# A change to a kernel

A Trainium2 kernel in Tile. Each change is traced through the code before it is run; then its result is given, and at the end why.

## The inputs

From the reference program:

~~~python
D_MODEL = 1024
BATCH = 1
SEQ = 512
DEPTH = 1
RET_HEADS = 4
RET_DK = 128
RET_DV = 256
RET_CHUNK = 128
SWA_HEADS = 8
SWA_KV_HEADS = 2
SWA_DH = 64
WINDOW = 128
D_FF = 4 * D_MODEL
EPS = 1e-6
RET_QK = RET_HEADS * RET_DK
RET_V = RET_HEADS * RET_DV
SWA_Q = SWA_HEADS * SWA_DH
SWA_KV = SWA_KV_HEADS * SWA_DH
IN_SPLITS = (RET_QK, RET_QK, RET_V, RET_V, SWA_Q, SWA_KV, SWA_KV, D_MODEL, D_MODEL)
D_IN = sum(IN_SPLITS)
SPLIT_IDX = tuple(int(i) for i in np.cumsum(IN_SPLITS)[:-1])
kernel_name = "hybrid_retention_swa_sinks_block"
_drawn_inputs = setup_inputs
def setup_inputs(seed: int = 0) -> dict:
    key = jax.random.key(seed)
    ks = jax.random.split(key, 13)
    f32 = jnp.float32
    def dense(k, fan_in, fan_out):
        return jax.random.normal(k, (DEPTH, fan_in, fan_out), f32) * (fan_in ** -0.5)
    def gain(k):
        return 1.0 + 0.02 * jax.random.normal(k, (DEPTH, D_MODEL), f32)
    return {
        "x": jax.random.normal(ks[0], (BATCH, SEQ, D_MODEL), f32),
        "pre_mix_norm": gain(ks[1]),
        "w_in": dense(ks[2], D_MODEL, D_IN),
        "w_ret_out": dense(ks[3], RET_V, D_MODEL),
        "w_swa_out": dense(ks[4], SWA_Q, D_MODEL),
        "w_out": dense(ks[5], D_MODEL, D_MODEL),
        "sinks": 0.5 * jax.random.normal(ks[6], (DEPTH, SWA_HEADS), f32),
        "post_mix_norm": gain(ks[7]),
        "pre_mlp_norm": gain(ks[8]),
        "w_up": dense(ks[9], D_MODEL, D_FF),
        "w_down": dense(ks[10], D_FF, D_MODEL),
        "post_mlp_norm": gain(ks[11]),
    }
def setup_inputs(seed=0):
    import zlib
    import numpy as np
    out = dict(_drawn_inputs(seed))
    spreads = {}
    factors = {'post_mix_norm': 10.402, 'pre_mlp_norm': 44.528, 'post_mlp_norm': 58.345}
    for name, (base, spread) in spreads.items():
        noise = np.random.default_rng([zlib.crc32(name.encode()), seed]).standard_normal(out[name].shape)
        drawn = base * np.exp(spread * noise) if base else spread * noise
        out[name] = __import__('jax').numpy.asarray(drawn.astype(out[name].dtype))
    for name, factor in factors.items():
        out[name] = (out[name] * factor).astype(out[name].dtype)
    return out
~~~

## The kernel

This version passes the check below. Parts that the changes do not touch are left out, as marked.

~~~python
from contextlib import ExitStack
import numpy as np
import concourse.bass as bass
import concourse.tile as tile
from concourse import mybir
from concourse.masks import make_identity
from concourse._compat import with_exitstack
F32 = mybir.dt.float32
F32R = mybir.dt.float32r
AF = mybir.ActivationFunctionType
ALU = mybir.AluOpType
PSUM = bass.MemoryType.PSUM
P = 128
D_MODEL = 1024
SEQ = 512
NT = SEQ // P
KD = D_MODEL // P
# ... lines 18 to 22 left out
SWA_DH = 64
# ... lines 24 to 35 left out
C_QR, C_KR, C_VR, C_GR, C_QS, C_KS, C_GATE_R = (0, 512, 1024, 2048, 3072, 3584, 3840)
def log_gammas():
    return np.log(1.0 - np.exp2(-5.0 - np.arange(RET_HEADS, dtype=np.float64)))
def decay_table():
    pos = np.arange(P)
    t = np.where(
        pos[None, :] >= pos[:, None],
        np.exp(-log_gammas()[:, None, None] * (pos[:, None] + 1)), 0.0,
    )
    return np.ascontiguousarray((t * RET_DK**-0.5).transpose(1, 0, 2).astype(np.float32))
def chunk_table():
    pos, lg = np.arange(P)[:, None], log_gammas()[None, :]
    t = np.stack([np.exp(lg * (P - 1 - pos)) * RET_DK**-0.5, EPS * np.exp(-2 * lg * (pos + 1))], 1)
    return np.ascontiguousarray(t.astype(np.float32))
def distance_table():
    dist = (np.arange(P)[:, None] + P) - np.arange(2 * P)[None, :]
    return np.where((dist >= 0) & (dist < P), -dist, MASKED).astype(np.float32)
def alibi_slope(head):
    return 2.0 ** (-8.0 / SWA_HEADS * (head + 1))
def pair_blocks(w):
    nk, npair = w.shape[0] // P, w.shape[1] // 256
    t = w.reshape(2, nk // 2, P, npair, 2, P).transpose(3, 2, 4, 0, 1, 5)
    return np.ascontiguousarray(
        np.stack([t[:, :, 1, 1], t[:, :, 1, 0], t[:, :, 0, 0], t[:, :, 0, 1]], 2)
    )
def down_blocks(w):
    t = w.reshape(4, 4, 2, P, 2, 512).transpose(2, 4, 0, 3, 1, 5)
    return np.ascontiguousarray(t)
def wide_blocks(w):
    return np.ascontiguousarray(w.reshape(2, 4, P, 2, 512).transpose(3, 0, 2, 1, 4))
def query_key_pairs(w):
    return np.concatenate(
        [w[:, c + h * RET_DK : c + (h + 1) * RET_DK]
         for h in PAIRED for c in (C_QR, C_KR)], 1
    )
def f(ap):
    return ap.bitcast(F32)
@with_exitstack
def block_kernel(ctx, tc, x, xT, pre_mix, w_in, w_qk, w_v, w_g, w_gate, w_ret, w_swa, w_out, sinks, post_mix,
# ... lines 75 to 81 stand in the diff
    small = ctx.enter_context(tc.tile_pool(name="small", bufs=4))
    def bank(shape, name="ps"):
        return psum.tile(shape, F32, tag="ps", name=name)
    def pad(pool, size, name="pad"):
        pool.tile([P, size // 4], F32, name=name, bufs=1)
    ident = const.tile([P, P], F32, name="ident")
    make_identity(nc, ident)
    mhalf = const.tile([P, 4], F32, name="mhalf")
    nc.vector.memset(mhalf, -0.5)
    early = const.tile([P, 4], F32, name="early")
    qscale = const.tile([P, SWA_HEADS // 2], F32, name="qscale")
# ... lines 93 to 98 left out
    pad(const, 96)
    nc.scalar.mul(early, mhalf, 1.0)
    def rstd_of(sumsq, n, scale):
        ms = small.tile([P, 4], F32, name="ms")
        r = small.tile([P, 4], F32, name="rstd")
        nc.vector.tensor_scalar(ms[:, :n], sumsq, scale, EPS, op0=ALU.mult, op1=ALU.add)
        last["rstd"] = nc.gpsimd.tensor_tensor(r[:, :n], ms[:, :n], mhalf[:, :n], op=ALU.pow)
        return r
    last = {}
    def split(hi, lo, src):
        last["hi"] = nc.scalar.copy(hi, src)
        last["prior"] = last.get("split")
        last["split"] = nc.vector.tensor_tensor(lo, src, f(hi), op=ALU.subtract)
    def raw_tile(shape):
        return stream.tile(shape, F32, name="raw", tag="raw", bufs=2)
# ... lines 114 to 119 left out
    def parts(src, shape, front=False):
        hi, lo = place("whi", shape, front), place("wlo", shape, front)
        split(hi, lo, src)
        return hi, lo
    def load_feature_pair(w, c0):
        nk = w.shape[0] // P
        raw = raw_tile([P, nk, 256])
        nc.sync.dma_start(raw, w[:, c0 : c0 + 256].rearrange("(k p) c -> p k c", p=P))
        return [parts(raw[:, :, b * P : (b + 1) * P], [P, nk, P]) for b in range(2)]
    def load_blocks(w, cols):
        raw = raw_tile([P, 2, KD, P])
# ... lines 131 to 133 left out
    def block_parts(raw):
        return [parts(raw[:, b], [P, KD, P], True) for b in range(2)]
    def load_moving(w, r0, nr, c0, width):
        raw = raw_tile([P, nr, width])
        nc.sync.dma_start(
            raw, w[r0 * P : (r0 + nr) * P, c0 : c0 + width].rearrange("(k p) c -> p k c", p=P)
        )
        return moving_parts(raw)
    def moving_parts(raw, after=None):
        nr, width = raw.shape[1], raw.shape[2]
        h = nr // 2
        tiles = [parts(raw[:, :h, :], [P, h, width], True)]
        with ExitStack() as queue:
            if after:
                queue.enter_context(tc.issue_after(after.ins))
            tiles.append(parts(raw[:, h:, :], [P, h, width], True))
        return [(tiles[k // h][0][:, k % h, :], tiles[k // h][1][:, k % h, :]) for k in range(nr)]
    def mm3(ps, a, b, first, last, more=False):
        (ah, al), (bh, bl) = a, b
        nc.tensor.matmul(ps, ah, bh, start=first, stop=False, skip_group_check=more)
        nc.tensor.matmul(ps, ah, bl, start=False, stop=False, skip_group_check=more)
        return nc.tensor.matmul(ps, al, bh, start=False, stop=last, skip_group_check=more)
    later = []
    def wino_pool(stack, side="left"):
        return stack.enter_context(tc.tile_pool(name="wx", bufs=1, side=side))
    def wino_tokens(b11, b12, b21, b22, f, dst):
        f11, f12, f21, f22 = f
        nc.vector.tensor_tensor(f11, f11, f12, op=ALU.subtract)
        nc.vector.tensor_tensor(f12, f22, f12, op=ALU.subtract)
        nc.vector.scalar_tensor_tensor(f22, f22, -1.0, f11, op0=ALU.mult, op1=ALU.subtract)
        nc.vector.scalar_tensor_tensor(f21, f22, -1.0, f21, op0=ALU.mult, op1=ALU.subtract)
        split(dst[0][:, 0], dst[1][:, 0], f11)
        split(dst[0][:, 2], dst[1][:, 2], f12)
        split(dst[0][:, 1], dst[1][:, 1], f22)
        later.append(lambda: split(dst[0][:, 3], dst[1][:, 3], f21))
        sums = [tuple(d[:, i] for d in dst) for i in range(4)]
        return {"11": b11, "21": b21, "22": b22, "t1": sums[0], "t2": sums[1],
                "t3": sums[2], "t4": sums[3]}
    def wino_sums(pool, w, bufs=2):
        return sums_into(pool.tile([P, 2, 4, P], F32, name="rs", bufs=bufs), w)
    def sums_into(rs, w):
        last["sums"] = nc.sync.dma_start(rs, w[:, 1:3])
        with ExitStack() as queue:
            if "tokens" in last:
                queue.enter_context(tc.issue_after(last["tokens"].ins))
            nc.gpsimd.dma_start(rs, w[:, 0:2], accum_op=ALU.add)
        return rs
    def wino_load(w):
        raw = raw_tile([P, 3, 4, P])
        nc.sync.dma_start(raw[:, 0:2], w[:, 2:4])
        nc.sync.dma_start(raw[:, 2], w[:, 0])
        return raw
    def wino_weights(wx, rs, raw, px=None, places=None):
        a11, a12, a22 = raw[:, 0], raw[:, 1], raw[:, 2]
        def two(t, i, j):
            return {i: tuple(a[:, 0] for a in t), j: tuple(a[:, 1] for a in t)}
        w = two(parts(raw[:, :2], [P, 2, 4, P]), "11", "12")
        yield w
        w.update(two(parts(rs, [P, 2, 4, P]), "s1", "s3"))
        nc.vector.tensor_tensor(rs[:, 0], rs[:, 0], a11, op=ALU.add)
        last["sum"] = nc.vector.tensor_tensor(rs[:, 1], rs[:, 0], a12, op=ALU.add)
        yield w
        p24 = places[0] if places else [
            (px or wx).tile([P, 2, 4, P], F32R, name=f"p24{i}") for i in range(2)
        ]
        split(p24[0], p24[1], rs)
        w.update(two(p24, "s2", "s4"))
        yield w
        with tc.issue_after(last["hi"].ins):
            p22 = places[1] if places else [
                wx.tile([P, 4, P], F32R, name=f"p22{i}") for i in range(2)
            ]
            split(p22[0], p22[1], a22)
        w["22"] = tuple(p22)
        yield w
    def wino_first(steps):
        return list(steps)[-1]
    def wino_product(ps, a, b, first=True):
        for k in range(4):
            mm3(
                ps, tuple(o[:, k] for o in a), tuple(o[:, k] for o in b),
                first and k == 0, k == 3, not first,
            )
    def entry(ps, left, right):
        nc.tensor.matmul(ps, f(left), f(right), start=True, stop=True)
    def wino_pair(wx, a, b, out, then=None, enter=False, behind=None):
        both = bank([P, 2, 256], "wino")
        chain = both[:, 0]
        p25 = bank([P, 2, 256], "wino")
        p3 = bank([P, 256], "wino")
        def product(ps, x, y, first=True):
            wino_product(ps, a[x], b[y], first)
        if enter:
            entry(both[:, 1, :ENTRY], a["11"][0][:, 0], b["11"][0][:, 0, :ENTRY])
        product(chain, "11", "11")
        steps = nxt = None
        with ExitStack() as queue:
            if behind:
                queue.enter_context(tc.issue_after(behind.ins))
            last["chain"] = nc.scalar.copy(out[:, 0], chain)
        with tc.issue_after(last["chain"].ins):
            if then:
                steps = then()
                nxt = next(steps)
            while later:
                later.pop()()
        product(p25[:, 0], "12", "21")
        nc.vector.tensor_tensor(out[:, 0], p25[:, 0], out[:, 0], op=ALU.add)
        product(chain, "s2", "t2", False)
        product(p3, "s4", "22")
        last["chain2"] = nc.scalar.copy(out[:, 1], chain)
        with tc.issue_after(last["chain2"].ins):
            nc.vector.tensor_tensor(out[:, 1], p3, out[:, 1], op=ALU.add)
            if steps:
                next(steps)
        product(chain, "s3", "t3", False)
        product(p25[:, 1], "s1", "t1")
        last["chain3"] = nc.scalar.copy(out[:, 3], chain)
        with tc.issue_after(last["chain3"].ins):
            if steps:
                next(steps)
        product(chain, "22", "t4", False)
        nc.vector.tensor_tensor(
            out[:, 1:4:2], out[:, 1:4:2], p25[:, 1:2].to_broadcast([P, 2, 256]), op=ALU.add
        )
        if steps:
            next(steps)
        return nxt, chain
    accpool = ctx.enter_context(tc.tile_pool(name="accpool", bufs=1))
    hctx = ExitStack()
    hpool = hctx.enter_context(tc.tile_pool(name="hpool", bufs=1))
    pad(hpool, 192)
    hT = [hpool.tile([P, KD, SEQ], F32R, name=f"hT{i}") for i in range(2)]
    hsum = [hpool.tile([P, 4, 4, 256], F32R, name=f"hsum{i}") for i in range(2)]
    bctx = ExitStack()
    kvpool = bctx.enter_context(tc.tile_pool(name="kvpool", bufs=1))
    kv = kvpool.tile([P, NT, 256], F32, name="kv")
    sctx = ExitStack()
    side = ctx.enter_context(tc.tile_pool(name="side", bufs=1, side="right"))
    pad(side, 96)
    xTpool = sctx.enter_context(tc.tile_pool(name="xTpool", bufs=1, side="right"))
    xTs = xTpool.tile([P, KD, SEQ], F32, name="xTs", tag="xs")
# ... lines 276 to 278 left out
    xg = [xgpool.tile([P, KD, SEQ], F32R, name=f"xg{i}") for i in range(2)]
# ... lines 280 to 283 left out
    with tc.high_priority(offset=1000):
        nc.vector.memset(ones, 1.0)
    raw_kv = raw_tile([P, KD, 256])
    for k in range(KD):
# ... lines 288 to 290 left out
        nc.sync.dma_start(raw_kv[:, k], w_in[k * P : (k + 1) * P, C_KS : C_KS + 256])
    raw_q = raw_tile([P, KD, 256])
    for i in range(2):
        rows = slice(i * D_MODEL // 2, (i + 1) * D_MODEL // 2)
        nc.sync.dma_start(
            raw_q[:, i * KD // 2 : (i + 1) * KD // 2],
            w_in[rows, C_QS : C_QS + 256].rearrange("(k p) c -> p k c", p=P),
# ... lines 298 to 301 left out
    warm = bank([P, P], "warm")
    for _ in range(WARM):
        nc.tensor.matmul(warm, ones, ones, start=True, stop=True)
    def split_scaled(hi, lo, src, scale):
        nc.scalar.mul(hi, src, scale)
        nc.vector.scalar_tensor_tensor(lo, src, scale, f(hi), op0=ALU.mult, op1=ALU.subtract)
    def xcol(k, t):
        return tuple(a[:, k, t * P : (t + 1) * P] for a in xg)
    kv_ps = [bank([P, 256], "ptok") for _ in range(NT)]
    for k in range(KD):
        halves = (slice(0, 256), slice(256, 512)) if k == 0 else (slice(0, 512),)
        for i, c in enumerate(halves):
            split_scaled(xg[0][:, k, c], xg[1][:, k, c], xTs[:, k, c], gT[:, k : k + 1])
            if i == 0:
                split(wkv[0][:, k], wkv[1][:, k], raw_kv[:, k])
        for t in range(NT):
            mm3(kv_ps[t], xcol(k, t), tuple(a[:, k] for a in wkv), k == 0, k == KD - 1)
    rstd = [None] * NT
    diag = [None] * NT
    def token_factors(t):
        ss = small.tile([P, 2], F32, name="ss", tag="ss", bufs=2)
        if "junk" not in last:
            last["junk"] = accpool.tile([P, D_MODEL], F32, name="junk", tag="acc")
# ... lines 325 to 328 left out
        nc.vector.tensor_scalar(diag[t], ident, rstd[t], None, op0=ALU.mult)
    def norm_input(k):
        nc.vector.scalar_tensor_tensor(
            xTs[:, k], xTs[:, k], gT[:, k : k + 1], R, op0=ALU.mult, op1=ALU.mult
        )
        split(hT[0][:, k], hT[1][:, k], xTs[:, k])
    def quad(a, i, j):
        return a[:, 4 * i : 4 * i + 4, 256 * j : 256 * j + 256]
    def project_block(w, src=hT, amid=None):
        ps = bank([P, SEQ], "pblk")
        for k in range(KD):
            if amid and k == KD // 2:
                amid()
            mm3(
                ps, (w[0][:, k, :], w[1][:, k, :]), tuple(a[:, k, :] for a in src),
# ... lines 344 to 346 left out
    def factor_rows():
        R_ps = bank([P, SEQ], "R")
        for t in range(NT):
            nc.tensor.matmul(R_ps[:, t * P : (t + 1) * P], ones, diag[t], start=True, stop=True)
        R = xgpool.tile([P, SEQ], F32, name="R")
        nc.scalar.copy(R, R_ps)
        return R
    def half_parts(src):
        hi, lo = place("whi", [P, KD, P]), place("wlo", [P, KD, P])
        for i in range(2):
            k = slice(i * KD // 2, (i + 1) * KD // 2)
            split(hi[:, k], lo[:, k], src[:, k])
        return hi, lo
    wq = [half_parts(raw_q[:, :, :P]), parts(raw_q[:, :, P:], [P, KD, P])]
# ... lines 361 to 363 left out
    qs_ps = [project_block(wq[0], xg), project_block(wq[1], xg, lambda: R.append(factor_rows()))]
    R = R[0]
    with tc.issue_after(last["square"].ins):
# ... lines 367 to 369 left out
    dpool = bctx.enter_context(tc.tile_pool(name="dpool", bufs=2))
# ... lines 371 to 376 left out
    def swa_queries(i, ps):
        if i % 2 == 0:
            q_tiles.append(dpool.tile([P, 2, SEQ], F32, name="qs", tag="qs"))
# ... lines 380 to 384 left out
    def swa_scores(b, qs):
# ... lines 386 to 389 left out
        for blk in range(NT):
            k0 = max(blk - 1, 0) * P
            k1 = (blk + 1) * P
            for g in range(2):
                rows = slice(g * SWA_DH, (g + 1) * SWA_DH)
# ... lines 395 to 400 left out
        for g in range(2):
            head = 2 * b + g
            s = dpool.tile([P, NT, 2 * P], F32, name="s", tag="s")
            for bp in range(2):
                ps = banks[bp][g]
                for i in range(2):
                    blk = 2 * bp + i
                    lo = P if blk == 0 else 0
# ... lines 409 to 413 left out
            for blk in range(NT):
                lo = P if blk == 0 else 0
# ... lines 416 to 424 left out
            for blk in range(NT):
                lo = P if blk == 0 else 0
# ... lines 427 to 464 left out
    def ret_keys(kT, h):
        ps = bank([P, NT - 1, P], "ret_k")
# ... lines 467 to 469 left out
        scale = chunk_sb[:, 0, h : h + 1]
# ... lines 471 to 476 left out
        ps = bank([P, NT, P], "ret_s")
# ... lines 478 to 510 left out
    def ret_values(q, pt, states, v, h):
# ... lines 512 to 538 left out
        def scale():
# ... lines 540 to 557 left out
        raw = raw_tile([P, 4, 512])
# ... lines 559 to 561 left out
        both = pool.tile([P, 2, 4, 512], F32, name="acc", **kw)
# ... lines 563 to 567 left out
    def wide(w_, sx, sy, out, late=False):
        def c(i, half, tb):
            return out[:, 2 * half + tb, i * 512 : (i + 1) * 512]
        def product(ps, w, y, first=True):
            for tb in range(2):
                for k in range(4):
                    mm3(
                        ps[tb], tuple(o[:, k, tb * P : (tb + 1) * P] for o in hB[y]), w[k],
                        first and k == 0, k == 3, not first,
                    )
        def two():
            return [bank([P, 512], "wide") for _ in range(2)]
        chain = two()
# ... lines 581 to 650 left out
        ps = bank([P, SEQ])
# ... lines 652 to 680 left out
    def ret_pair(a, b):
        qk = [rpool.tile([P, SEQ], F32, name="qk", tag="qk") for _ in range(2)]
        out = [t[:, i * 256 : (i + 1) * 256] for t in qk for i in range(2)]
        chain, p25, p3 = bank([P, 256], "rpair"), bank([P, 2, 256], "rpair"), bank([P, 256], "rpair")
        def first():
# ... lines 686 to 693 left out
        def second(evict):
            wino_product(chain, a["s3"], b["t3"], False)
            with tc.issue_after(nc.scalar.mul(out[3], chain, -1.0).ins):
                next(evict)
            wino_product(p25[:, 1], a["s1"], b["t1"])
            nc.vector.tensor_tensor(out[1], p25[:, 1], out[1], op=ALU.add)
            nc.vector.tensor_tensor(out[3], out[3], p25[:, 1], op=ALU.subtract)
            wino_product(chain, a["22"], b["t4"], False)
            nc.scalar.mul(out[2], chain, -1.0)
        return first, second, qk
# ... lines 704 to 708 left out
    hB = wino_tokens(
        *(tuple(quad(a, i, j) for a in hT) for i in range(2) for j in range(2)),
        [quad(xTs, i, j) for i in range(2) for j in range(2)], hsum,
    )
    swaT_all = xTpool.tile([P, 2, 4, SEQ], F32R, name="swaT", tag="xs")
    swaT = [swaT_all[:, i] for i in range(2)]
    probs = swa_scores(0, qs[0])
    with tc.issue_after(last["score"].ins):
        later.pop()()
    next(steps)
    for i in range(3):
# ... lines 720 to 723 left out
        if i == 1:
            rs = dpool.tile([P, 2, 4, P], F32, name="rs1", tag="qs")
            qk_sums = {1: sums_into(rs, w_qk[0])}
        if i == 2:
            early_qk = accpool.tile([P, 6, 4, P], F32R, name="early_qk", tag="acc")
# ... lines 729 to 733 left out
    retn_all = accpool.tile([P, 2, NT, 512], F32, name="retn", tag="acc")
    retns = [retn_all[:, i] for i in range(2)]
    scales = []
    for h in range(RET_HEADS):
        if 0 < h < RET_HEADS - 1:
            wqk = load_qk(h + 1)
        with ExitStack() as queue:
            if h and h not in PAIRED:
                queue.enter_context(tc.issue_after(last["block"].ins))
            v = parts(vg[:, :, h * RET_DV : (h + 1) * RET_DV], [P, NT, RET_DV])
# ... lines 744 to 752 left out
        elif h + 1 in PAIRED:
            first, second, (qT, kT) = ret_pair(wqk, hB)
            first()
            if scales:
                with tc.issue_after(last["pair2"].ins):
                    scales.pop()()
# ... lines 759 to 766 left out
        if h == 0:
# ... lines 768 to 770 left out
            wx = wino_pool(gctx)
            pad(wx, 64)
            qk_sums[3] = wino_sums(wx, w_qk[1])
# ... lines 774 to 781 left out
        scales.append(ret_values(q_now, pt, states, v, h))
        if h == RET_HEADS - 1:
            for _ in range(4):
                next(steps)
            with tc.issue_after(last["prior"].ins):
                scales.pop()()
        elif h + 2 >= RET_HEADS or h + 2 not in PAIRED:
            scales.pop()()
        if h + 1 < RET_HEADS:
            qc = [rpool.tile([P, SEQ - P], F32R, name=f"qc{i}", bufs=1) for i in range(2)]
            split(qc[0], qc[1], qT[:, P:])
    rctx.close()
    for _ in steps:
        pass
    xyctx.close()
    for i, t in [(1, t) for t in range(NT)] + [(0, t) for t in range(NT)]:
        r, g = retns[i][:, t], vg[:, t, i * 512 : (i + 1) * 512]
        with ExitStack() as queue:
            if i:
                queue.enter_context(tc.issue_after(last["split"].ins))
            nc.vector.tensor_tensor(r, r, g, op=ALU.mult)
# ... lines 803 to 815 stand in the diff
            mm3(
                ps, tuple(a[:, r, (fb % 2) * P : (fb % 2 + 1) * P] for a in ws),
                tuple(a[:, r, :] for a in swaT), r == 0, r == 3,
            )
        return ps
    def load_swa(bp):
        raw = raw_tile([P, 4, 256])
        nc.sync.dma_start(
            raw, w_swa[:, bp * 256 : (bp + 1) * 256].rearrange("(k p) c -> p k c", p=P)
        )
# ... lines 826 to 862 stand in the diff
                if b == 0:
                    nc.scalar.activation(sg, sg, AF.Sigmoid)
                else:
                    nc.scalar.activation(g[:, 3], g[:, 3], AF.Sigmoid, scale=-1.0)
                    nc.scalar.activation(g[:, 2], g2, AF.Sigmoid, scale=-1.0)
                if name == "s":
# ... lines 869 to 909 stand in the diff
    wpool = wctx.enter_context(tc.tile_pool(name="wpool", bufs=1))
    pad(wpool, 256)
    mctx = ExitStack()
    mpool = mctx.enter_context(tc.tile_pool(name="mpool", bufs=16))
    fctx = ExitStack()
# ... lines 915 to 921 stand in the diff
                w_out[kq * 512 : (kq + 1) * 512, n * 512 : (n + 1) * 512].rearrange(
                    "(k p) c -> p k c", p=P
                ),
            )
            for k2 in range(2):
                sl = slice(kq * 4 + k2 * 2, kq * 4 + k2 * 2 + 2)
                split(wo[n][0][:, sl, :], wo[n][1][:, sl, :], raw[:, k2 * 2 : k2 * 2 + 2, :])
# ... lines 929 to 935 stand in the diff
            lo = mpool.tile([P, SEQ], F32R, name="mlo", tag="m")
            split(hi, lo, sig[2 * bp + b])
            merged.append((hi, lo))
    actx.close()
    sctx.close()
    gpool = ctx.enter_context(tc.tile_pool(name="gpool", bufs=1, side="right"))
    x1 = [gpool.tile([P, D_MODEL], F32, name="x1", bufs=NT) for _ in range(NT)]
    uc = [None] * 3 + [gpool.tile([P, 4, 4, 256], F32, name="uc3")]
    tctx = ExitStack()
    tmp = tctx.enter_context(tc.tile_pool(name="tmp", bufs=3, side="right"))
    fpool = fctx.enter_context(tc.tile_pool(name="fpool", bufs=1))
# ... lines 947 to 949 left out
    nc.sync.dma_start(g_post, post_mix.to_broadcast([P, D_MODEL]))
    nc.sync.dma_start(g_mlp, pre_mlp.to_broadcast([P, D_MODEL]))
    for t in range(NT):
        nc.sync.dma_start(x1[t], x[t * P : (t + 1) * P, :])
    def square_sum(srcs, junk):
        ss = small.tile([P, 2], F32, name="ss2", tag="ss", bufs=2)
        for i, s in enumerate(srcs):
            c = slice(i * 512, (i + 1) * 512)
            nc.scalar.activation(junk[:, c], s, AF.Square, accum_out=ss[:, i : i + 1])
        nc.vector.tensor_add(ss[:, 0:1], ss[:, 0:1], ss[:, 1:2])
        return rstd_of(ss[:, 0:1], 1, 1.0 / D_MODEL)
    h2 = []
    for half in range(2):
# ... lines 963 to 976 stand in the diff
                hn = tmp.tile([P, D_MODEL], F32, name="zg")
                r = square_sum(zs[t], hn)
                zg = tmp.tile([P, D_MODEL], F32, name="zg")
                for n in range(2):
                    c = slice(n * 512, (n + 1) * 512)
                    nc.vector.tensor_tensor(zg[:, c], zs[t][n], g_post[:, c], op=ALU.mult)
                nc.vector.scalar_tensor_tensor(
                    x1[tt], zg, r[:, 0:1], x1[tt], op0=ALU.mult, op1=ALU.add
                )
                r = square_sum([x1[tt][:, :512], x1[tt][:, 512:]], hn)
                nc.vector.scalar_tensor_tensor(hn, x1[tt], r[:, 0:1], g_mlp, op0=ALU.mult, op1=ALU.mult)
                h2.append(hn)
    NH = 2
# ... lines 990 to 993 left out
    uc[0] = accpool.tile([P, 4, 4, 256], F32, name="uc0", tag="acc")
# ... lines 995 to 998 left out
    pad(h2pool, 192)
# ... lines 1000 to 1003 left out
    px = uctx.enter_context(tc.tile_pool(name="px", bufs=1))
    pad(px, 64)
    wx = wino_pool(uctx)
    pctx = ExitStack()
    ppool = pctx.enter_context(tc.tile_pool(name="ppool", bufs=1))
    pad(ppool, 192)
    h2b = [ppool.tile([P, 4, 256], F32R, name=f"h2b{i}") for i in range(2)]
    quads = [
        [tuple(a[:, 0] for a in h2c), tuple(h2b)],
        [tuple(a[:, 1] for a in h2c), tuple(h2d)],
    ]
    h2f = [[uc[3][:, 2 * i + j] for j in range(2)] for i in range(2)]
    def up_half(fp, b, w, half, amid=None):
        both = bank([P, 2, 256], "up")
        ps = both[:, 0]
        if (fp, b, half) == (0, 0, 0):
            entry(both[:, 1, :ENTRY], w[0][:, 0], quads[0][0][0][:, 0, :ENTRY])
        for k in range(KD):
            kw = (k + 4) % KD if b else k
            done = mm3(
                ps, (w[0][:, kw, :], w[1][:, kw, :]),
                tuple(a[:, k % 4] for a in quads[k // 4][half]), k == 0, k == KD - 1,
            )
            if amid and k == 1:
                amid(done.ins)
        dst = uc[fp // 4][:, 2 * b + half, fp % 4]
        nc.scalar.activation(dst, ps, AF.Relu)
        nc.scalar.activation(dst, dst, AF.Square)
    def transpose_h2(half):
        for kp in range(KD // 2):
            ps = bank([P, 2, 256], "tin")
            for k in range(2):
                kk = 2 * kp + k
                for t in range(2):
                    nc.tensor.transpose(
                        ps[:, k, t * P : (t + 1) * P],
                        h2[2 * half + t][:, kk * P : (kk + 1) * P], ident,
                    )
            i, k0 = kp // 2, 2 * (kp % 2)
            hi, lo = quads[i][half]
            if half and kp == KD // 2 - 1:
                rows = h2[2 * half + 1][:, kk * P : (kk + 1) * P]
                entry(bank([P, ENTRY], "entry"), rows, quads[0][0][0][:, 0, :ENTRY])
            split(hi[:, k0 : k0 + 2], lo[:, k0 : k0 + 2], ps)
            nc.scalar.copy(h2f[i][half][:, k0 : k0 + 2], ps)
    held = {}
    def load_up_pair(fp):
        raw = raw_tile([P, 4, 4, P])
        nc.sync.dma_start(raw, w_up[fp])
        return [
            parts(raw[:, q : q + 2].rearrange("p q k c -> p (q k) c"), [P, KD, P]) for q in (2, 0)
        ]
    def first_ups(half, fps, amid=None):
        for fp in fps:
            if half == 0:
                held[fp] = load_up_pair(fp)
            for b in range(2):
                up_half(fp, b, held[fp][b], half, amid if b and fp == NH - 1 else None)
    with tc.high_priority(offset=H2_AHEAD):
        transpose_h2(0)
    h2B = dict(zip(("11", "21", "22"), (quads[0][0], quads[1][0], quads[1][1])))
    h2B.update({f"t{i + 1}": tuple(d[:, i] for d in h2s) for i in range(4)})
    h2_sums, ready = [], {}
    def token_sums(f11, f12, f21, f22, dst):
        def put(i, src):
            split(dst[0][:, i], dst[1][:, i], src)
        def first():
            nc.vector.tensor_tensor(f11, f11, f12, op=ALU.subtract)
            nc.vector.tensor_tensor(f12, f22, f12, op=ALU.subtract)
            nc.vector.scalar_tensor_tensor(f22, f22, -1.0, f11, op0=ALU.mult, op1=ALU.subtract)
            put(1, f22)
        def rest():
            put(2, f12)
            with tc.issue_after(last["sum"].ins):
                nc.vector.scalar_tensor_tensor(
                    f21, f22, -1.0, f21, op0=ALU.mult, op1=ALU.subtract
                )
            with tc.issue_after(ready["hi"].ins), tc.issue_after(ready["split"].ins):
                put(0, f11)
            later.append(lambda: put(3, f21))
        return first, rest
    def second_half(ins):
        with tc.high_priority(offset=CHAIN_AHEAD), tc.issue_after(ins):
# ... lines 1087 to 1120 left out
    def up_pair(fp, a):
        j, i = fp // 4, fp % 4
        r = uc[j][:, :, i]
        a, r2 = wino_pair(
            wx, a, h2B, r, (lambda: up_weights(fp + 1)) if fp < 15 else None,
            behind=ready["hi"] if fp == NH else None,
        )
        def finish():
            for b in range(2):
                rb = r[:, 2 * b : 2 * b + 2]
                if b == 0:
                    nc.scalar.activation(rb, rb, AF.Relu)
                else:
                    nc.scalar.activation(r[:, 3], r[:, 3], AF.Relu, scale=-1.0)
                    nc.scalar.activation(r[:, 2], r2, AF.Relu, scale=-1.0)
                nc.scalar.activation(rb, rb, AF.Square)
            if i == 3:
                nc.vector.tensor_tensor(uc[j][:, 1], uc[j][:, 3], uc[j][:, 1], op=ALU.subtract)
# ... lines 1139 to 1154 left out
    def left(j, q):
        hi, lo = (ring.tile([P, 4, 256], F32R, name=f"left{i}") for i in range(2))
# ... lines 1157 to 1160 left out
    def product(ps, a, b, h, first, last, tb, c=slice(0, 512)):
        for i in (2 * h, 2 * h + 1):
            mm3(
                ps[tb], tuple(o[:, i, tb * P : (tb + 1) * P] for o in a),
                tuple(o[:, i % 2, c] for o in b[h]), first and i == 0, last and i == 3,
            )
# ... lines 1167 to 1184 left out
    ring = ctx.enter_context(tc.tile_pool(name="ring", bufs=2))
# ... lines 1186 to 1188 left out
        with tc.high_priority(offset=LEFT_AHEAD if j == 0 else 0):
# ... lines 1190 to 1243 left out
    for tb in range(2):
        nc.scalar.copy(p1c[tb], p1[tb])
        v = fin.tile([P, 512], F32, name="c", bufs=2)
        nc.vector.tensor_tensor(v, p2[tb], p1c[tb], op=ALU.add)
# ... lines 1248 to 1253 left out
    c2 = dpool2.tile([P, 2, 512], F32, name="c2", tag="rs")
    def step_p6(j):
        if j >= T2_DMA:
            nc.vector.tensor_tensor(tch[j], tch[j], rb[j], op=ALU.add)
        a, b = left(j, 1), right(tch[j])
        t_add(tch[j], 1, 0, j)
        done = nc.vector.tensor_tensor(uc[j][:, 1], uc[j][:, 2], uc[j][:, 1], op=ALU.subtract)
        if j == 0:
            with tc.issue_after(done.ins):
                for tb in range(2):
                    nc.vector.tensor_tensor(p15[tb], p1c[tb], p5[tb], op=ALU.add)
# ... lines 1265 to 1281 left out
    def combine(tb):
        nc.vector.tensor_tensor(p15[tb], p6[tb], p15[tb], op=ALU.subtract)
        nc.vector.tensor_tensor(u3[tb], p6[tb], p1c[tb], op=ALU.subtract)
        nc.vector.tensor_tensor(p1c[tb], p3[tb], p15[tb], op=ALU.add)
        squares(tb, 1, p1c[tb])
        nc.vector.tensor_tensor(u3[tb], p7[tb], u3[tb], op=ALU.add)
        v = c2[:, tb]
        nc.vector.tensor_tensor(v, p7[tb], p15[tb], op=ALU.add)
        squares(2 + tb, 0, v)
        outz[2 + tb] = v
    for j in range(2):
        a, b = left(j, 3), right(tch[j])
        for h in range(2):
            for tb in range(2):
                product(p4, a, b, h, j == 0, j == 1 and tb == 1, tb)
# ... lines 1297 to 1301 left out
    ab.append((left(3, 3), None))
    behind = last["split"].ins
    with tc.issue_after(behind):
        weigh(1, p1c[1])
    ab[1] = (ab[1][0], right(tch[3]))
    with tc.issue_after(last["split"].ins):
        for tb in range(2):
            residual(tb, factor(tb), ((0, outz[tb]), (512, p1c[tb])))
    for j in (2, 3):
        for h in range(2):
            product(p4, *ab[j - 2], h, False, j == 3, 0)
    nc.vector.tensor_tensor(u3[0], p4[0], u3[0], op=ALU.subtract)
# ... lines 1314 to 1316 left out
    with tc.issue_after(behind):
        nc.vector.tensor_tensor(u3[1], p4[1], u3[1], op=ALU.subtract)
    z = junks.tile([P, 512], F32, name="junk2")
    for i in range(2):
        c = slice(i * 256, (i + 1) * 256)
        ps = bank([P, 256], "p4c")
        for j in (2, 3):
            for h in range(2):
                product([None, ps], *ab[j - 2], h, j == 2, j == 3, 1, c)
        nc.vector.tensor_tensor(u3[1][:, c], ps, u3[1][:, c], op=ALU.add)
        if i == 0:
            squares(3, 1, u3[1][:, c])
            nc.vector.tensor_tensor(z[:, c], u3[1][:, c], g_out[:, c], op=ALU.mult)
    junk = junks.tile([P, 512], F32, name="junk2")
    ms = fin.tile([P, 1], F32, name="msf", bufs=6)
    nc.vector.tensor_tensor_reduce(
        junk[:, c], u3[1][:, c], u3[1][:, c], 1.0 / D_MODEL, ms0[3][:, 0:1], ALU.mult, ALU.add,
# ... lines 1334 to 1337 left out
    nc.vector.tensor_tensor(z[:, c], u3[1][:, c], g_out[:, c], op=ALU.mult)
    residual(3, r, ((512, outz[3]), (0, z)))
_INS = ['x', 'xT', 'pre_mix_norm', 'w_in', 'w_qk', 'w_v', 'w_g', 'w_gate', 'w_ret_out', 'w_swa_out', 'w_out', 'sinks', 'post_mix_norm',
        'pre_mlp_norm', 'w_up', 'w_down', 'post_mlp_norm']
def kernel(**inputs):
    import concourse.bacc as bacc
    from concourse.bass_utils import run_bass_kernel_spmd
    nc = bacc.Bacc("TRN2", target_bir_lowering=False, num_devices=1, dynamic_dma_scratch_size=1024)
    arrays, args = {}, []
    w_in = np.asarray(inputs["w_in"])
    inputs = dict(
        inputs, w_in=w_in[:, :, :C_GATE_R],
        xT=np.asarray(inputs["x"])[0].T.reshape(KD, P, SEQ),
        pre_mix_norm=np.asarray(inputs["pre_mix_norm"]).reshape(KD, P).T,
        w_qk=pair_blocks(query_key_pairs(w_in[0])),
# ... lines 1353 to 1358 stand in the diff
    given = [(n, np.ascontiguousarray(inputs[n])) for n in _INS]
    for name, a in given + [("decay", decay_table()), ("chunk", chunk_table()), ("dist", distance_table())]:
        arrays[f"in_{name}"] = a
        args.append(
            nc.dram_tensor(f"in_{name}", a.shape, mybir.dt.from_np(a.dtype), kind="ExternalInput").ap()
        )
    args.append(nc.dram_tensor("out_0", (1, SEQ, D_MODEL), F32, kind="ExternalOutput").ap())
    with tile.TileContext(nc) as tc:
        block_kernel(tc, *args)
    r = run_bass_kernel_spmd(nc, [arrays], core_ids=[0])
    return r.results[0]["out_0"]
~~~

## The check

Each version is built for the chip and then run in the instruction-level simulator with its race detector on. The run must end, and the outputs must be finite and agree with the reference within bounds. A version can fail by a data race, a semaphore race, a deadlock, NaN or inf, wrong values, a read of memory that it has not written, or a refusal by the build. The simulator fills memory that was never written with NaN and refuses most reads of bytes that still belong to an earlier tile. Tile gives a tile its slot at its first write; tiles of one tag take their slots in the order in which the code first writes them, while other ready work may be reordered; a deadlock over slots is found when the kernel is built.

## Change 1, to the kernel above

~~~diff
--- before.py
+++ after.py
@@ -75,7 +75,7 @@
                  pre_mlp, w_up, w_down, post_mlp, decay, chunk, dist, out):
     nc = tc.nc
     x, out = x[0], out[0]
-    w_in, w_ret, w_swa, w_out = (w[0] for w in (w_in, w_ret, w_swa, w_out))
+    w_in, w_swa, w_out = (w[0] for w in (w_in, w_swa, w_out))
     const = ctx.enter_context(tc.tile_pool(name="const", bufs=1))
     stream = ctx.enter_context(tc.tile_pool(name="stream", bufs=4))
     psum = ctx.enter_context(tc.tile_pool(name="psum", bufs=8, space=PSUM))
@@ -803,13 +803,19 @@
         nc.scalar.activation(g, g, AF.Sigmoid)
         nc.vector.tensor_tensor(r, r, g, op=ALU.mult)
     def ret_out(fb):
-        r = retns[fb // 4]
+        r, k = retns[fb // 4], fb % 4
         ps = bank([P, SEQ], "ret_t")
         for t in range(NT):
             nc.tensor.transpose(
-                ps[:, t * P : (t + 1) * P], r[:, t, (fb % 4) * P : (fb % 4 + 1) * P], ident
+                ps[:, t * P : (t + 1) * P], r[:, t, k * P : (k + 1) * P], ident
             )
-        split(retT[0][:, fb, :], retT[1][:, fb, :], ps)
+        if fb < 4:
+            split(retA[0][:, k], retA[1][:, k], ps[:, :256])
+            nc.scalar.copy(retf[0][:, k], ps[:, :256])
+            nc.scalar.copy(retf[1][:, k], ps[:, 256:])
+        else:
+            split(retB[0][:, k], retB[1][:, k], ps)
+            nc.scalar.copy(f(retC)[:, k], ps)
     def swa_out(fb, ws):
         ps = bank([P, SEQ], "ys")
         for r in range(4):
@@ -826,37 +832,78 @@
         return parts(raw, [P, 4, 256])
     actx = ExitStack()
     apool = actx.enter_context(tc.tile_pool(name="apool", bufs=1, side="right"))
-    retT = [apool.tile([P, KD, SEQ], F32R, name=f"retT{i}") for i in range(2)]
+    retA = [apool.tile([P, 4, 256], F32R, name=f"retA{i}") for i in range(2)]
+    retB = [apool.tile([P, 4, SEQ], F32R, name=f"retB{i}") for i in range(2)]
+    retC = apool.tile([P, 4, SEQ], F32R, name="retC")
+    retD = apool.tile([P, 256], F32R, name="retD")
+    ret_low = [quad(hT[0], 0, 1), retC[:, :, 256:], quad(hT[1], 0, 1), retC[:, :, :256]]
+    retf = [f(ret_low[0]), f(ret_low[2]), f(ret_low[3]), f(ret_low[1])]
     ys_all = vpool.tile([P, KD, SEQ], F32, name="ys", tag="vg")
     ys = [ys_all[:, fb] for fb in range(KD)]
     for bp in range(KD // 2):
         ws = load_swa(bp)
         for fb in (2 * bp, 2 * bp + 1):
             nc.scalar.copy(ys[fb], swa_out(fb, ws))
-        if bp:
-            for fb in range(8 * (bp - 1) // 3, 8 * bp // 3):
+        if 0 < bp < 3:
+            for fb in range(4 * (2 - bp), 4 * (3 - bp)):
                 ret_out(fb)
+    ret_high = xTpool.tile([P, 4096], F32R, name="ret_high", tag="xs")
+    highs = [
+        ret_high[:, 48 + 1024 * q : 48 + 1024 * q + n * 256].rearrange("p (k c) -> p k c", k=n)
+        for q, n in ((0, 4), (1, 4), (2, 4), (3, 3))
+    ]
+    class Rows:
+        def __init__(self, *rows):
+            self.rows = rows
+        def __getitem__(self, key):
+            return self.rows[key[1]]
+    f11, f12, f21, f22 = retf
+    nc.vector.tensor_tensor(f11, f11, f12, op=ALU.subtract)
+    nc.vector.scalar_tensor_tensor(f22, f22, -1.0, f11, op0=ALU.mult, op1=ALU.subtract)
+    nc.vector.scalar_tensor_tensor(f12, f22, -1.0, f12, op0=ALU.mult, op1=ALU.subtract)
+    nc.vector.tensor_tensor(f12, f12, f11, op=ALU.subtract)
+    nc.vector.scalar_tensor_tensor(f21, f22, -1.0, f21, op0=ALU.mult, op1=ALU.subtract)
+    def ret_split(q):
+        def put(hi, lo):
+            nc.scalar.copy(hi, f(lo))
+            nc.vector.tensor_tensor(lo, f(lo), f(hi), op=ALU.subtract)
+        if q < 3:
+            put(highs[q], ret_low[q])
+        else:
+            put(highs[3], ret_low[3][:, :3])
+            put(retD, ret_low[3][:, 3])
+    rB = {
+        "11": tuple(retA), "21": tuple(a[:, :, :256] for a in retB),
+        "22": tuple(a[:, :, 256:] for a in retB),
+    }
+    for q in range(3):
+        rB[f"t{q + 1}"] = (highs[q], ret_low[q])
+    rB["t4"] = (Rows(*(highs[3][:, k] for k in range(3)), retD), ret_low[3])
     sgr = accpool.tile([P, 4, 4, 256], F32, name="sgr", tag="acc")
     sig = [None] * KD
-    gates = [(name, bp) for bp in range(KD // 2) for name in "rs"]
-    def gate_sums(i):
-        name, bp = gates[i]
-        return wino_sums(wx, w_gate[bp + (KD // 2 if name == "s" else 0)])
+    items = ["r0", "s0", "r1", "y0", "s1", "r2", "y1", "s2", "r3", "y2", "s3", "y3"]
+    def source(n):
+        name, bp = items[n][0], int(items[n][1])
+        return w_ret[bp] if name == "y" else w_gate[bp + (KD // 2 if name == "s" else 0)]
+    def item_sums(n):
+        return wino_sums(wx, source(n))
     with tc.issue_after(last["pow1"].ins):
-        rsum = [gate_sums(0)]
-    def gate_weights(n):
-        name, bp = gates[n]
-        if len(rsum) < len(gates):
-            rsum.append(gate_sums(len(rsum)))
-        return wino_weights(wx, rsum[n], wino_load(w_gate[bp + (KD // 2 if name == "s" else 0)]))
-    def gate(n, a, then):
-        name, bp = gates[n]
-        if name == "s":
+        rsum = [item_sums(0)]
+    def item_weights(n):
+        if len(rsum) < len(items):
+            rsum.append(item_sums(len(rsum)))
+        return wino_weights(wx, rsum[n], wino_load(source(n)))
+    def item(n, a):
+        name, bp = items[n][0], int(items[n][1])
+        if name == "r":
+            g = sgr[:, bp]
+        else:
             g = apool.tile([P, 4, 256], F32, name="sgs", bufs=1)
-        else:
-            g = sgr[:, bp]
-        a, g2 = wino_pair(wx, a, hB, g, then, n % 2 == 0)
-        def finish():
+        a, g2 = wino_pair(
+            wx, a, rB if name == "y" else hB, g,
+            (lambda: item_weights(n + 1)) if n + 1 < len(items) else None, n % 3 == 0,
+        )
+        def gate():
             for b in range(2):
                 fb = 2 * bp + b
                 sg = g[:, 2 * b : 2 * b + 2].rearrange("p h c -> p (h c)")
@@ -869,41 +916,26 @@
                     nc.vector.tensor_tensor(ys[fb], ys[fb], sg, op=ALU.mult)
                 else:
                     sig[fb] = sg
-        later.append(finish)
-        if n == len(gates) - 1:
-            later.pop()()
+        def product():
+            r = sgr[:, bp]
+            nc.vector.tensor_tensor(r[:, :2], g[:, :2], r[:, :2], op=ALU.mult)
+            nc.vector.tensor_tensor(sig[2 * bp], sig[2 * bp], ys[2 * bp], op=ALU.add)
+            nc.vector.tensor_tensor(r[:, 3], g[:, 3], r[:, 3], op=ALU.mult)
+            nc.vector.tensor_tensor(r[:, 2], g2, r[:, 2], op=ALU.mult)
+            nc.vector.tensor_tensor(
+                sig[2 * bp + 1], ys[2 * bp + 1], sig[2 * bp + 1], op=ALU.subtract
+            )
+        later.append(product if name == "y" else gate)
         return a
-    def ret_weights(bp):
-        raw = raw_tile([P, KD, 256])
-        nc.sync.dma_start(raw, w_ret[:, bp * 256 : (bp + 1) * 256].rearrange("(k p) c -> p k c", p=P))
-        wr = []
-        for b in range(2):
-            wr.append(parts(raw[:, :, b * P : (b + 1) * P], [P, KD, P]))
-            yield wr
-        yield wr
-        yield wr
-    def ret_proj(bp, wr):
-        for b in range(2):
-            fb = 2 * bp + b
-            ps = bank([P, SEQ], "yr")
-            for k in range(KD):
-                mm3(
-                    ps, tuple(a[:, k, :] for a in wr[b]),
-                    tuple(a[:, k, :] for a in retT), k == 0, k == KD - 1,
-                )
-            nc.vector.tensor_tensor(sig[fb], ps, sig[fb], op=ALU.mult)
-            nc.vector.tensor_add(sig[fb], sig[fb], ys[fb])
     with tc.issue_after(last["pow1"].ins):
-        a = wino_first(gate_weights(0))
-    for bp in range(KD // 2):
-        a = gate(2 * bp, a, lambda: gate_weights(2 * bp + 1))
-        wr = gate(2 * bp + 1, a, lambda: ret_weights(bp))
-        if bp < KD // 2 - 1:
-            with tc.issue_after(last["chain3"].ins):
-                a = wino_first(gate_weights(2 * bp + 2))
-            while later:
-                later.pop()()
-            ret_proj(bp, wr)
+        a = wino_first(item_weights(0))
+    for n in range(len(items)):
+        a = item(n, a)
+        if n < 3:
+            for q in ((1, 2), (0,), (3,))[n]:
+                ret_split(q)
+    later.pop()()
+    pad(apool, 64)
     gctx.close()
     hctx.close()
     wctx = ExitStack()
@@ -915,7 +947,7 @@
     wo = []
     def load_wo(n, pool):
         wo.append([pool.tile([P, KD, 512], F32R, name=f"wo{i}{n}") for i in range(2)])
-        for kq in range(2):
+        for kq in (1, 0) if n == 0 else (0, 1):
             raw = raw_tile([P, 4, 512])
             nc.sync.dma_start(
                 raw,
@@ -929,7 +961,6 @@
     merged = []
     for bp in range(KD // 2):
         if bp == KD // 2 - 1:
-            ret_proj(bp, wr)
             load_wo(0, wpool)
         for b in range(2):
             hi = mpool.tile([P, SEQ], F32R, name="mhi", tag="m")
@@ -963,14 +994,16 @@
         zs = [[None, None], [None, None]]
         for n in range(2):
             for t in range(2):
-                tt = 2 * half + t
-                ps = bank([P, 512])
-                for k in range(KD):
-                    mm3(
-                        ps, tuple(a[:, tt * P : (tt + 1) * P] for a in merged[k]),
-                        tuple(a[:, k, :] for a in wo[n]), k == 0, k == KD - 1,
-                    )
-                zs[t][n] = ps
+                zs[t][n] = bank([P, 512])
+            first = half == n == 0
+            for ks in ((4, 5), (0, 1, 2, 3), (6, 7)) if first else (range(KD),):
+                for t in range(2):
+                    tt = 2 * half + t
+                    for k in ks:
+                        mm3(
+                            zs[t][n], tuple(a[:, tt * P : (tt + 1) * P] for a in merged[k]),
+                            tuple(a[:, k, :] for a in wo[n]), k == (4 if first else 0), k == KD - 1,
+                        )
         with tc.high_priority(offset=CHAIN_AHEAD):
             for t in range(2):
                 tt = 2 * half + t
@@ -1353,6 +1386,7 @@
         w_v=wide_blocks(w_in[0, :, C_VR:C_GR]),
         w_g=wide_blocks(w_in[0, :, C_GR:C_QS]),
         w_gate=pair_blocks(w_in[0, :, C_GATE_R:]),
+        w_ret_out=pair_blocks(np.asarray(inputs["w_ret_out"])[0]),
         w_up=pair_blocks(np.asarray(inputs["w_up"])[0]),
         w_down=down_blocks(np.asarray(inputs["w_down"])[0]),
     )
~~~

### Trace

**1. The diff, hunk by hunk.**
- Line 78: `w_ret` keeps its leading axis, and `kernel` passes `pair_blocks(...)`.
- `ret_out`: writes `retA`, `retB`, `retf` and `retC` instead of `retT`.
- `apool`: `retA` 2×4096 B, `retB` 2×8192 B, `retC` 8192 B, `retD` 1024 B. `ret_low` aliases two quarters of `hT` and both halves of `retC`.
- `ret_high`: third tile of tag `xs`, with token combinations and `ret_split`.
- `items`: twelve Winograd products; `sgs` (one buffer) now serves names `s` and `y`.
- `later` takes `gate` or `product`; `ret_weights` and `ret_proj` are removed.
- `load_wo`: order of `kq` for `n == 0`. Output projection: k order for the first group.

**2. Weight layout.** `w_ret_out[0]` is 1024×1024, so nk=8 and npair=4, and the result is (4, 128, 4, 4, 128). `w_ret[bp]` is [128,4,4,128]. `wino_load` reads indices 2:4 and 0; `wino_sums` reads 1:3 and adds 0:2. These are the same uses as for `w_gate`. Index 2 is block 11, 3 is 12, 0 is 22 and 1 is 21. This agrees.

**3. Is every retention quarter written?** At bp=1 the range is 4..7, at bp=2 it is 0..3. For fb=0, `retA[:,0]` and `retf[0]` take tokens 0..255, and `retf[1]` takes 256..511. For fb=4, `retB[:,0]` and `retC[:,0]` take all 512. `retf` maps f11 to `hT[0]`, f12 to `hT[1]`, f21 to `retC[:,:,:256]` and f22 to `retC[:,:,256:]`. Block 12 is not needed raw by `rB`. `quad(hT[i],0,1)` is not in `hB`, whose keys are 11, 21, 22 and the sums, so the later gates lose nothing.

**4. Are the combinations those of `wino_tokens`?** f11 becomes b11−b12. f22 becomes −(b22+b11−b12). f12 becomes (b22+b11−b12)−b12, and then minus f11 gives b22−b12. f21 becomes (b22+b11−b12)−b21. With `ret_low` order 0,1,2,3 these are t1, t2, t3, t4, the same signs as before.

**5. Splits and `Rows`.** `put` copies a rounded high part, then forms the low part in place from float32 views; both final writes are F32R. The largest `ret_high` index is 48+3072+768=3888, below 4096. `o[:, k]` on `Rows` yields `rows[k]`: k=0 gives `highs[3][:,0]`, k=3 gives `retD`. The splits run after items 0, 1 and 2; `y0` is item 3. `entry` at n=3, 6, 9 reads `rB["11"][0][:,0]`, a real tile. All operands are in SBUF or are single PSUM inputs, on ACT or DVE.

**6. Slots of `ret_high` and `rs`.** The last `swaT` readers, `swa_out` for fb=6 and 7, come before `ret_high` in code, so tag `xs` turns over. `item_weights(0)` adds sum 1. During item 0, `item_weights(1)` adds sum 2 into the slot of sum 0, whose readers finished in `wino_first`. At item 10, `item_weights(11)` finds twelve sums and adds none.

**7. `p24` and `p22`, one buffer each.** The third `next(steps)` writes the next item's `p24` after the `s2`, `s4` products; the fourth writes `p22` after the `22` product. No reader of the old tiles follows in code.

**8. `sgs`, one buffer. Who is the last reader of each tile when the next one is first written?** The tile comes from `apool.tile([P, 4, 256], F32, name="sgs", bufs=1)`. Its first write is `last["chain"] = nc.scalar.copy(out[:, 0], chain)`. The closure reading the previous item's result runs only afterwards, inside `with tc.issue_after(last["chain"].ins):` at `while later: later.pop()()`.
- Items 0 to 2 (`r0`, `s0`, `r1`): item 2 writes `sgr`, and the gate of `s0` runs there. `sgs` is then free for item 3.
- Items 3 and 4 (`y0`, `s1`): the copy of item 4 needs the slot of `y0`. Its remaining readers are those of `product`, all on `nc.vector`. The edge of `issue_after` reaches only instructions on the copy's engine, ACT, so these multiplies get none. They need only finished products, `sgr`, `ys` and `sig`, so they can run ahead of the copy. No cycle arises here. Pairs 6/7 and 9/10 behave alike.
- Items 10 and 11 (`s3`, `y3`): the closure left by item 10 is `gate`. It holds `nc.scalar.activation(sg, sg, AF.Sigmoid)`, with `sg` a view of the `s3` tile, and also activations on `g[:, 3]` and `g[:, 2]`. These are ACT instructions.

**9. Following items 10 and 11.** In item 11, `g` is a new `sgs` tile, and `last["chain"]` is the ACT copy into its `out[:, 0]`. That copy needs the only slot, which is freed after every accessor of the `s3` tile. Those accessors include the Sigmoid activations. They are traced inside `issue_after(last["chain"].ins)`, so on ACT each has an edge behind that copy. The copy waits for the release, the release waits for the activations, and the activations wait for the copy.

Could another edge or engine choice break it? Both sides are written as `nc.scalar`, so the engine is fixed. `behind` is None, which only removes an edge from the copy. `then` is None at n=11, which leaves the `while later` loop unchanged. Nothing pops `later` between items 10 and 11: the loop has `if n < 3`, and the `later.pop()()` beside it follows the loop.

**10. Did the old order avoid this?** Names alternated `r`, `s`, so each `s` gate ran beside a copy into `sgr`, or in the explicit drain, or for the last one at once after its own pair. No two `sgs` tiles met across a pending gate. The new adjacency is what introduces the cycle.

**11. Signs of `product`.** `g[:, 3]` and `g2` carry negated values; `sig[2*bp+1]` is formed as `ys - sig`, which restores the sign. `sig` and `ys` for bp=0 come from items 0 and 1, before the closure of item 3.

**12. Output projection.** For half=n=0, k runs 4,5,0,1,2,3,6,7: start at 4, stop at 7, per bank. The two `zs` banks are separate tiles, so one start does not clear the other's bits. `load_wo` writes both `kq` halves with `sl` following `kq`.

**13. Space.** `apool` exchanges 32768 B for 33792 B plus a 64 B pad. The total cannot be formed from the printed lines, and growth is about 1 KiB.

**14. Weighing.** Arithmetic, layouts and aliases agree. The cycle on `sgs` between items 10 and 11 does not depend on a schedule, and it is met during the build's slot allocation. Space remains a small alternative. The forecast is a deadlock found by the build.

Verdict before the run: it deadlocks (chance of passing: 6 in 100).

### Result

The version deadlocked.

~~~text
DeadlockException: Deadlock detected!
Tile sgs_3832 (needed by I-3848, InstTensorCopy from kernel.py::233) is waiting for a slot of tag 'sgs' (without tag= or offset=, a tile's tag is its name) of pool 'apool' (bufs=1); all of that tag's slots are held by sgs_3712.
Tile raw_4011 (needed by I-4012, InstDMACopy from kernel.py::952) is waiting for a slot of tag 'raw' (without tag= or offset=, a tile's tag is its name) of pool 'stream' (bufs=2); all of that tag's slots are held by raw_3972, raw_3978.
If the tiles on a line above must be live at the same time, raise bufs= for their tag or give some of them another tag.
  line 1400, in kernel: with tile.TileContext(nc) as tc:
~~~

## Trying a fix

Steps 8 and 9 found this fault: `I-3848` is the copy of item 11 into `out[:, 0]`, `sgs_3832` its tile and `sgs_3712` that of item 10, whose Sigmoids are queued behind the copy. The `raw_4011` line likely follows from that stall. The pending `gate` must be emitted before item 11, as the old code did for its last gate.

~~~diff
--- before.py
+++ after.py
@@ -927,4 +927,6 @@
             )
         later.append(product if name == "y" else gate)
+        if n == len(items) - 2:
+            later.pop()()
         return a
     with tc.issue_after(last["pow1"].ins):
~~~

At n == 10 `later` holds only the gate of `s3`, and its activations need nothing from item 11, so `sgs_3712` can be released before the copy. Item 11 then finds `later` empty, and its own `product` is popped after the loop, with `ys` and `sig` ready. No bytes are added. Pairs y to s have only vector readers pending. The remaining risk is a fault in space, values or slots of the later stages, which this deadlock hid. Chance of passing: 83 in 100.

The patched version was refused by the build.

~~~text
DOES NOT COMPILE: [INTERNAL_ERROR] [NCC_INLA001] Unhandled exception with message: === BIR verification failed ===
Reason: Instruction output is consumed by FP32r matmult I-549 but is not rounded to FP32r
Instruction: I-2388
Opcode: TensorCopy
Instruction Source: (TensorCopy: I-2388)Source Kernel "kernel:"File "kernel.py",line 814
Output index: 0
Argument AP:
Access Pattern: [[4096,128],[1,256]]
Offset: 256
Memory Location: {hT0_93}@SB<0,69952>(128x16384)#Internal DebugInfo: <hT0_93||[128, 8, 512]>
[cut]
~~~

### A second try, on top of the first

The build now reaches verification, so the first deadlock is gone and a fault that it hid shows. Line 814 is `nc.scalar.copy(retf[0][:, k], ps[:, :256])`. `retf[0]` is the float32 view of `quad(hT[0], 0, 1)`, whose row 0 starts at element 256, the printed offset. `hT0_93` is also read by the FP32r matmul `I-549`, an earlier instruction by its number. A later rounded write by `put` therefore does not excuse the unrounded one. The aliasing in `ret_low` and `retf` set this off; step 5 looked only at the final writes. The same slip stands in both `hT` quarters, in `f(retC)` and in the in-place combinations. Raw values need float32 tiles of their own. Two `raw` tiles of 8192 B hold all four quarters without new space, provided they are released before `wino_load` needs their slots.

~~~diff
--- before.py
+++ after.py
@@ -816,5 +816,6 @@
         else:
             split(retB[0][:, k], retB[1][:, k], ps)
-            nc.scalar.copy(f(retC)[:, k], ps)
+            nc.scalar.copy(retf[2][:, k], ps[:, :256])
+            nc.scalar.copy(retf[3][:, k], ps[:, 256:])
     def swa_out(fb, ws):
         ps = bank([P, SEQ], "ys")
@@ -838,5 +839,4 @@
     retD = apool.tile([P, 256], F32R, name="retD")
     ret_low = [quad(hT[0], 0, 1), retC[:, :, 256:], quad(hT[1], 0, 1), retC[:, :, :256]]
-    retf = [f(ret_low[0]), f(ret_low[2]), f(ret_low[3]), f(ret_low[1])]
     ys_all = vpool.tile([P, KD, SEQ], F32, name="ys", tag="vg")
     ys = [ys_all[:, fb] for fb in range(KD)]
@@ -845,7 +845,8 @@
         for fb in (2 * bp, 2 * bp + 1):
             nc.scalar.copy(ys[fb], swa_out(fb, ws))
-        if 0 < bp < 3:
-            for fb in range(4 * (2 - bp), 4 * (3 - bp)):
-                ret_out(fb)
+    ret_raw = [raw_tile([P, 2, 4, 256]) for _ in range(2)]
+    retf = [ret_raw[i][:, j] for i in range(2) for j in range(2)]
+    for fb in (4, 5, 6, 7, 0, 1, 2, 3):
+        ret_out(fb)
     ret_high = xTpool.tile([P, 4096], F32R, name="ret_high", tag="xs")
     highs = [
@@ -865,12 +866,15 @@
     nc.vector.scalar_tensor_tensor(f21, f22, -1.0, f21, op0=ALU.mult, op1=ALU.subtract)
     def ret_split(q):
-        def put(hi, lo):
-            nc.scalar.copy(hi, f(lo))
-            nc.vector.tensor_tensor(lo, f(lo), f(hi), op=ALU.subtract)
+        src = (f11, f22, f12, f21)[q]
+        def put(hi, lo, src):
+            nc.scalar.copy(hi, src)
+            nc.vector.tensor_tensor(lo, src, f(hi), op=ALU.subtract)
         if q < 3:
-            put(highs[q], ret_low[q])
+            put(highs[q], ret_low[q], src)
         else:
-            put(highs[3], ret_low[3][:, :3])
-            put(retD, ret_low[3][:, 3])
+            put(highs[3], ret_low[3][:, :3], src[:, :3])
+            put(retD, ret_low[3][:, 3], src[:, 3])
+    for q in range(4):
+        ret_split(q)
     rB = {
         "11": tuple(retA), "21": tuple(a[:, :, :256] for a in retB),
@@ -934,7 +938,4 @@
     for n in range(len(items)):
         a = item(n, a)
-        if n < 3:
-            for q in ((1, 2), (0,), (3,))[n]:
-                ret_split(q)
     later.pop()()
     pad(apool, 64)
~~~

`hT`, `retC`, `retD` and `ret_high` now receive only F32R writes, while the combinations stay in float32 tiles. Source order f11, f22, f12, f21 gives t1 to t4 as before. Each new tile takes 2*4*256*4 = 8192 B, the size of `raw_kv`, so the pool does not grow. All `load_swa` calls precede them and all splits precede `item_weights(0)`, so no slot cycle is seen. A left-out line or a space or value fault in later stages remains the risk. Chance of passing: 80 in 100.

The patched version passed the check.

The pass confirms that both faults are cured for the check; the patched version was not run on a chip. The early pop puts the `s3` gate ahead of item 11's copy. The first try's "must be emitted before item 11" is too strict: by the slot rule a second `sgs` buffer, at 4096 B more, would also break the cycle. The second patch also gives up part of the staging: `ret_out` between the `swa_out` calls and `ret_split` between items 0 to 2. No run tested its hunks apart.

## Why change 1 failed

A slot is given at a tile's first write and released after all accessors, and `issue_after` adds edges on its anchor's engine; the code and Tile's description give both. A single-buffer tile therefore must not be first written by the anchor of its predecessor's deferred readers, or by an instruction for which that anchor waits, when those readers are on the anchor's engine. Before the change, the drain, or the immediate pop after the last gate, came first.

The second rule comes from the build's own message: an output that an FP32r matmul consumes must be rounded to FP32r. The refusal shows that it is applied to the tile's memory whichever write comes last, and a float32 view of an F32R tile is no way round it. Before the change, `retT` was written only by `split`, straight from PSUM, and `wino_tokens` formed its sums in the float32 tile `xTs` and rounded them into `hsum`.

On a chip. The build stops while the instructions are being ordered, so no program exists and nothing reaches a chip.

The trace in hindsight. The forecast was right, and by the right cause: steps 8 and 9 found the slot cycle between items 10 and 11.

Step 10 lists three cases for the `s` gates, and the first, "beside a copy into `sgr`", never occurred. For `bp` 0 to 2 it ran in the `while later` drain, and for `bp` 3 at once. The `r` closures ran beside the copy into `sgs`. The conclusion of that step stands.

Step 5 noted that "both final writes are F32R" and did not weigh the float32 writes to the same tiles before them. So step 14's "Arithmetic, layouts and aliases agree" is false for the aliases, which the build refused once the deadlock was gone.

The pass of the patched version, which keeps the `apool` tiles and the weight layout and forms the same combinations, bears out steps 2 and 4 and shows that the growth in step 13 fits.

To carry over. When a work list is reordered and closures are deferred into an `issue_after` block, check for each neighbouring pair that shares a single-buffer tag whether the anchor instruction is the new tile's first write, or waits for it, and whether the deferred readers of the old tile are on the anchor's engine. When float32 values are parked in a tile that FP32r matmuls read, check every write to it, not only the last.
